# Attention K/Q layout rework (zero-padded key copies, three query chunks, one output row buffer) and a split final RMSNorm tail

A Trainium2 kernel in raw Bass, reviewed for correctness before it was run.

## The reference

~~~python
import math
import jax, jax.numpy as jnp
from jax import lax
import numpy as np
D_MODEL = 1024
BATCH = 1
SEQ = 256
DEPTH = 2
N_MIXERS = 2
N_CONV_LAYERS = (DEPTH + 1) // 2
N_ATTN_LAYERS = DEPTH // 2
D_FF = 2816
CONV_WIDTH = 3
HEAD_DIM = 64
N_Q_HEADS = D_MODEL // HEAD_DIM
N_KV_HEADS = 4
GROUP = N_Q_HEADS // N_KV_HEADS
WINDOW = 128
BLOCK = 128
ROPE_THETA = 10000.0
RMS_EPS = 1e-6
kernel_name = "hybrid_shortconv_swa_sink_macaron"
def rmsnorm(x, g):
    x32 = x.astype(jnp.float32)
    y = x32 * lax.rsqrt(jnp.mean(x32 * x32, axis=-1, keepdims=True) + RMS_EPS)
    return y.astype(x.dtype) * g
def swiglu(x, w_in, w_out):
    gate, up = jnp.split(x @ w_in, 2, axis=-1)
    return (jax.nn.silu(gate) * up) @ w_out
def short_conv_mixer(h, w_in, conv_k, w_out):
    S = h.shape[1]
    gate_b, gate_c, u = jnp.split(h @ w_in, 3, axis=-1)
    z = gate_c * u
    zp = jnp.pad(z, ((0, 0), (CONV_WIDTH - 1, 0), (0, 0)))
    conv = conv_k[0] * zp[:, 0:S]
    for tap in range(1, CONV_WIDTH):
        conv = conv + conv_k[tap] * zp[:, tap:tap + S]
    return (gate_b * conv) @ w_out
def rope_tables(positions, dtype):
    inv_freq = ROPE_THETA ** (-jnp.arange(0, HEAD_DIM, 2, dtype=jnp.float32) / HEAD_DIM)
    ang = positions.astype(jnp.float32)[..., None] * inv_freq
    return jnp.cos(ang)[:, :, None, :].astype(dtype), jnp.sin(ang)[:, :, None, :].astype(dtype)
def apply_rope(t, cos, sin):
    t1, t2 = jnp.split(t, 2, axis=-1)
    return jnp.concatenate([t1 * cos - t2 * sin, t2 * cos + t1 * sin], axis=-1)
def banded_keys(t, nb):
    B = t.shape[0]
    tb = t.reshape(B, nb, BLOCK, N_KV_HEADS, HEAD_DIM)
    prev = jnp.concatenate([jnp.zeros_like(tb[:, :1]), tb[:, :-1]], axis=1)
    return jnp.concatenate([prev, tb], axis=2)
def sliding_window_attention(h, positions, w_qkv, sinks, w_o):
    B, S, _ = h.shape
    nb = S // BLOCK
    qkv = h @ w_qkv
    q, k, v = jnp.split(qkv, [N_Q_HEADS * HEAD_DIM, (N_Q_HEADS + N_KV_HEADS) * HEAD_DIM], axis=-1)
    q = q.reshape(B, S, N_Q_HEADS, HEAD_DIM)
    k = k.reshape(B, S, N_KV_HEADS, HEAD_DIM)
    v = v.reshape(B, S, N_KV_HEADS, HEAD_DIM)
    cos, sin = rope_tables(positions, h.dtype)
    q = apply_rope(q, cos, sin)
    k = apply_rope(k, cos, sin)
    qb = q.reshape(B, nb, BLOCK, N_KV_HEADS, GROUP, HEAD_DIM)
    kw = banded_keys(k, nb)
    vw = banded_keys(v, nb)
    scale = 1.0 / math.sqrt(HEAD_DIM)
    s = jnp.einsum('bnqkgd,bnskd->bnkgqs', qb, kw).astype(jnp.float32) * scale
    qi = jnp.arange(BLOCK)[:, None]
    kj = jnp.arange(2 * BLOCK)[None, :]
    dist = qi + BLOCK - kj
    in_band = (dist >= 0) & (dist < WINDOW)
    blk = jnp.arange(nb)[:, None, None]
    mask = in_band[None] & ((blk > 0) | (kj >= BLOCK)[None])
    s = jnp.where(mask[None, :, None, None], s, jnp.finfo(jnp.float32).min)
    sink = jnp.broadcast_to(sinks.astype(jnp.float32).reshape(1, 1, N_KV_HEADS, GROUP, 1, 1),
                            s.shape[:-1] + (1,))
    p = jax.nn.softmax(jnp.concatenate([s, sink], axis=-1), axis=-1)[..., :-1].astype(h.dtype)
    o = jnp.einsum('bnkgqs,bnskd->bnqkgd', p, vw).reshape(B, S, N_Q_HEADS * HEAD_DIM)
    return o @ w_o
def setup_inputs(seed: int = 0) -> dict:
    key = jax.random.key(seed)
    ks = jax.random.split(key, 20)
    D, F = D_MODEL, D_FF
    qkv_w = (N_Q_HEADS + 2 * N_KV_HEADS) * HEAD_DIM
    def nrm(k, shape, fan_in):
        return jax.random.normal(k, shape, jnp.float32) * (fan_in ** -0.5)
    def gain(k, shape):
        return 1.0 + 0.05 * jax.random.normal(k, shape, jnp.float32)
    x = jax.random.normal(ks[0], (BATCH, SEQ, D), jnp.float32)
    positions = jnp.broadcast_to(jnp.arange(SEQ, dtype=jnp.int32)[None, :], (BATCH, SEQ))
    return {
        "x": x,
        "positions": positions,
        "ln_ff1": gain(ks[1], (DEPTH, D)),
        "w_ff1_in": nrm(ks[2], (DEPTH, D, 2 * F), D),
        "w_ff1_out": nrm(ks[3], (DEPTH, F, D), F),
        "ln_mix": gain(ks[4], (DEPTH, D)),
        "ln_ff2": gain(ks[5], (DEPTH, D)),
        "w_ff2_in": nrm(ks[6], (DEPTH, D, 2 * F), D),
        "w_ff2_out": nrm(ks[7], (DEPTH, F, D), F),
        "conv_w_in": nrm(ks[8], (N_CONV_LAYERS, D, 3 * D), D),
        "conv_kernel": nrm(ks[9], (N_CONV_LAYERS, CONV_WIDTH, D), CONV_WIDTH),
        "conv_w_out": nrm(ks[10], (N_CONV_LAYERS, D, D), D),
        "attn_w_qkv": nrm(ks[11], (N_ATTN_LAYERS, D, qkv_w), D),
        "attn_sinks": 0.5 * jax.random.normal(ks[12], (N_ATTN_LAYERS, N_Q_HEADS), jnp.float32),
        "attn_w_o": nrm(ks[13], (N_ATTN_LAYERS, N_Q_HEADS * HEAD_DIM, D), N_Q_HEADS * HEAD_DIM),
        "ln_final": gain(ks[14], (D,)),
    }
def reference(x, positions, ln_ff1, w_ff1_in, w_ff1_out, ln_mix, ln_ff2, w_ff2_in, w_ff2_out,
              conv_w_in, conv_kernel, conv_w_out, attn_w_qkv, attn_sinks, attn_w_o, ln_final):
    for i in range(DEPTH):
        x = x + 0.5 * swiglu(rmsnorm(x, ln_ff1[i]), w_ff1_in[i], w_ff1_out[i])
        h = rmsnorm(x, ln_mix[i])
        j = i // N_MIXERS
        if i % N_MIXERS == 0:
            x = x + short_conv_mixer(h, conv_w_in[j], conv_kernel[j], conv_w_out[j])
        else:
            x = x + sliding_window_attention(h, positions, attn_w_qkv[j], attn_sinks[j], attn_w_o[j])
        x = x + 0.5 * swiglu(rmsnorm(x, ln_ff2[i]), w_ff2_in[i], w_ff2_out[i])
    return rmsnorm(x, ln_final)
_drawn_inputs = setup_inputs
def setup_inputs(seed=0):
    import zlib
    import numpy as np
    out = dict(_drawn_inputs(seed))
    spreads = {}
    factors = {'attn_sinks': 8.0}
    for name, (base, spread) in spreads.items():
        noise = np.random.default_rng([zlib.crc32(name.encode()), seed]).standard_normal(out[name].shape)
        drawn = base * np.exp(spread * noise) if base else spread * noise
        out[name] = __import__('jax').numpy.asarray(drawn.astype(out[name].dtype))
    for name, factor in factors.items():
        out[name] = (out[name] * factor).astype(out[name].dtype)
    return out
~~~

## The kernel before

This version passed the check below.

Parts that the change does not touch are left out, as marked.

~~~python
from contextlib import ExitStack
import math
import numpy as np
import concourse.bass as bass
from concourse import mybir
F32 = mybir.dt.float32
F32R = mybir.dt.float32r
I32 = mybir.dt.int32
ALU = mybir.AluOpType
ACT = mybir.ActivationFunctionType
AX = mybir.AxisListType
P = 128
D = 1024
SEQ = 256
NT = SEQ // P
KD = D // P
F = 2816
UNIT = 256
NJ = F // UNIT
W = 512
HALF = KD // 2
HD = 64
NKV = 4
NQ = 16
EPS = 1e-6
THETA = 10000.0
NEG = -3.4028234663852886e38
FF, CONV, ATTN = "ff", "conv", "attn"
STAGES = [FF, CONV, FF, FF, ATTN, FF]
IN_UNITS = {FF: NJ, CONV: 3 * D // W, ATTN: (NQ + 2 * NKV) * HD // W}
OUT_UNITS = {FF: NJ, CONV: D // UNIT, ATTN: D // UNIT}
IN_BASE = [sum(IN_UNITS[k] for k in STAGES[:s]) for s in range(len(STAGES) + 1)]
OUT_BASE = [sum(OUT_UNITS[k] for k in STAGES[:s]) for s in range(len(STAGES) + 1)]
FF_INDEX = {0: 0, 2: 1, 3: 2, 5: 3}
WARM_UP = 18
PIECES = 4
LOOP_FROM, LOOP_TURNS = 2, 4
Q = 32
CONV_COLS = [D, 2 * D, D + W, 2 * D + W, 0, W]
ATTN_COLS = [NQ * HD, 0, W]
GAIN_ROWS = len(STAGES) * KD
CONV_ROWS = 3 * KD
# ... lines 43 to 55 left out
    first = 8 * chunk + (0, 1, 4, 5)[r - 2]
    return 1, [first, first + 2]
GROUPS = 12
BATCH_LAST = [1, 5, 7, 11]
def exps_through(g):
    return sum(len(attention_group(n)[1]) for n in range(g + 1))
def late_out_at(n, kt):
    return 4 * (n - 2) + 2 * kt
def rope_writes(n):
    return 4 * n if n <= 2 else 8 + 2 * (n - 2)
def build(nc, x_in, positions, ln_ff1, w_ff1_in, w_ff1_out, ln_mix, ln_ff2, w_ff2_in, w_ff2_out,
          conv_w_in, conv_kernel, conv_w_out, attn_w_qkv, attn_sinks, attn_w_o, ln_final,
          inv_freq, out):
    w_in = {0: w_ff1_in[0], 1: conv_w_in[0], 2: w_ff2_in[0], 3: w_ff1_in[1], 4: attn_w_qkv[0], 5: w_ff2_in[1]}
    w_out = {0: w_ff1_out[0], 1: conv_w_out[0], 2: w_ff2_out[0], 3: w_ff1_out[1], 4: attn_w_o[0], 5: w_ff2_out[1]}
    gains = [ln_ff1, ln_mix, ln_ff2]
    with ExitStack() as ctx:
        def sb(name, shape, dt=F32):
            return ctx.enter_context(nc.sbuf_tensor(name, shape, dt))
        def sem(name):
            return ctx.enter_context(nc.semaphore(name))
# ... lines 77 to 99 left out
        pos_i = sb("pos_i", [P, NT], I32)
        pos_f = sb("pos_f", [P, NT])
        angle = sb("angle", [P, NT, HD // 2])
        turns = sb("turns", [P, NT, HD // 2])
        sin_t = sb("sin_t", [P, NT, HD // 2])
        cos_t = sb("cos_t", [P, NT, HD // 2])
        sq_sum = sb("sq_sum", [P, 2 * 7])
        mean_sq = sb("mean_sq", [P, 2 * 7])
        rstd = sb("rstd", [P, 2 * 7])
        minus_half = sb("minus_half", [P, 1])
        warm = sb("warm", [P, 1])
        row_max = sb("row_max", [P, NT, NQ])
        neg_max = sb("neg_max", [P, NT, NQ])
        sink_arg = sb("sink_arg", [P, NT, NQ])
        sink_exp = sb("sink_exp", [P, NT, NQ])
        prob_sum = sb("prob_sum", [P, NT, NQ])
        denom = sb("denom", [P, NT, NQ])
        inv_denom = sb("inv_denom", [P, NT, NQ])
        silu_buf = gated[:, 0:W].rearrange("p (t n) -> p t n", t=NT)
        hid_buf = gated[:, W:2 * W].rearrange("p (t n) -> p t n", t=NT)
        rope_cos = gated[:, 0:W]
        rope_sin = gated[:, W:2 * W]
        c_tok = scratch[:, 0:1024].rearrange("p (t n) -> p t n", t=NT)
        z_tok = scratch[:, 1024:2048].rearrange("p (t n) -> p t n", t=NT)
        PAD = SEQ + 2
        z_feat = scratch[:, 2048:2048 + KD * PAD].rearrange("p (k n) -> p k n", k=KD)
        conv_at = 2048 + KD * PAD
        conv_buf = scratch[:, conv_at:conv_at + KD * SEQ].rearrange("p (k n) -> p k n", k=KD)
        q_tok = scratch[:, 0:1024].rearrange("p (t n) -> p t n", t=NT)
        kd_tok = scratch[:, 1024:2048].rearrange("p (t n) -> p t n", t=NT)
        o_tok = kd_tok
        v_tok = scratch[:, 2048:2560].rearrange("p (t n) -> p t n", t=NT)
        qT = scratch[:, 2560:4608].rearrange("p (h n) -> p h n", h=NQ // 2)
        kT = scratch[:, 4608:5632].rearrange("p (h n) -> p h n", h=NKV)
        pT = scratch[:, 5632:6656].rearrange("p (s n) -> p s n", s=2)
        hT_f = scratch[:, 6144:6656].rearrange("p (k n) -> p k n", k=2)
        g_fin = scratch[:, 0:D]
        fin = scratch[:, D:3 * D].rearrange("p (t n) -> p t n", t=NT)
        acc = [[ctx.enter_context(nc.psum_tensor(f"acc{t}{h}", [P, W], F32)) for h in range(2)] for t in range(NT)]
        proj = [ctx.enter_context(nc.psum_tensor(f"proj{t}", [P, W], F32)) for t in range(NT)]
        tp = [ctx.enter_context(nc.psum_tensor(f"tp{i}", [P, W], F32)) for i in range(2)]
        tp4 = [b[:, :].rearrange("p (k n) -> p k n", k=HALF) for b in tp]
        scores = [acc[0], proj]
# ... lines 143 to 172 left out
        hT_lo_done = sem("hT_lo_done")
        ident_ready = sem("ident_ready")
        consts_ready = sem("consts_ready")
        cols_ps = sem("cols_ps")
        cols_ready = sem("cols_ready")
        vec_step = sem("vec_step")
        trig_arg = sem("trig_arg")
        trig_ready = sem("trig_ready")
        pads_ready = sem("pads_ready")
        c_ready = sem("c_ready")
        z_ready = sem("z_ready")
        z_ps = sem("z_ps")
        z_feat_ready = sem("z_feat_ready")
        conv_step = sem("conv_step")
        b_ps = sem("b_ps")
        y_f_ready = sem("y_f_ready")
        y_hi_done = sem("y_hi_done")
        y_lo_done = sem("y_lo_done")
        tables_ready = sem("tables_ready")
# ... lines 192 to 200 left out
        exp_done = sem("exp_done")
        sink_arg_ready = sem("sink_arg_ready")
        sink_exp_done = sem("sink_exp_done")
        probT_ps = sem("probT_ps")
        probT_ready = sem("probT_ready")
        pv_done = sem("pv_done")
        den_step = sem("den_step")
        o_ready = sem("o_ready")
        o_ps_T = sem("o_ps_T")
        fin_ready = sem("fin_ready")
        stored = sem("stored")
        def gain_of(m, half):
            layer, which = divmod(m, 3)
            at = (2 * which + layer) * KD + half * HALF
            return cols[:, at:at + HALF].unsqueeze(2).to_broadcast([P, HALF, P])
        block = ctx.enter_context(nc.Block())
        @block.sync
        def _(sp):
            def load_in(u, s, col, up=None, pieces=range(PIECES)):
                src = w_in[s].rearrange("(k p) n -> p k n", p=P)
                for q in pieces:
                    if not isinstance(u, int) or u >= 1:
                        sp.wait_ge(in_lo_done, PIECES * (u - 1) + q + 1)
                    ks = slice(2 * q, 2 * q + 2)
                    if up is None:
                        sp.dma_start(raw_in[:, ks, :], src[:, ks, bass.ds(col, W)]).then_inc(in_landed[q], 32)
                    else:
                        for n, at in enumerate((col, up)):
                            sp.dma_start(raw_in[:, ks, n * UNIT:(n + 1) * UNIT],
                                         src[:, ks, bass.ds(at, UNIT)]).then_inc(in_landed[q], 16)
            def load_out(o, s, row):
                for h in range(2):
                    if not isinstance(o, int) or o >= 1:
                        sp.wait_ge(out_lo_done, 2 * (o - 1) + h + 1)
                    sp.dma_start(raw_out[:, h, :], w_out[s][bass.ds(row + h * P, P), :]).then_inc(out_landed[h], 16)
            def first_in(s):
                if s == len(STAGES):
                    return
                col = {FF: 0, CONV: CONV_COLS[0], ATTN: ATTN_COLS[0]}[STAGES[s]]
                load_in(IN_BASE[s], s, col, F if STAGES[s] == FF else None)
            sp.dma_start(x[:, 0, :], x_in[0, 0:P, :]).then_inc(x_landed[0], 16)
            load_in(0, 0, 0, F, (0, 1))
            sp.dma_start(x[:, 1, :], x_in[0, P:2 * P, :]).then_inc(x_landed[1], 16)
            load_in(0, 0, 0, F, (2, 3))
            load_in(1, 0, UNIT, F + UNIT)
            sp.dma_start(sink[:, :], attn_sinks[0].partition_broadcast(P)).then_inc(pos_landed, 16)
            sp.dma_start(freq[:, :], inv_freq).then_inc(pos_landed, 16)
            with nc.allow_non_contiguous_dma(reason="256 positions, four bytes each"):
                sp.dma_start(pos_i[:, :], positions[0].rearrange("(t p) -> p t", p=P)).then_inc(pos_landed, 16)
            for s, kind in enumerate(STAGES):
                u, o = IN_BASE[s], OUT_BASE[s]
# ... lines 252 to 269 left out
                else:
                    for q in (1, 2):
                        load_in(u + q, s, ATTN_COLS[q])
                    load_out(o, s, 0)
                    load_out(o + 1, s, UNIT)
                    first_in(s + 1)
                    load_out(o + 2, s, 2 * UNIT)
                    load_out(o + 3, s, 3 * UNIT)
                    sp.wait_ge(out_used, OUT_BASE[s + 1])
                    sp.dma_start(g_fin, ln_final.partition_broadcast(P)).then_inc(g_fin_landed, 16)
            sp.wait_ge(fin_ready, 2)
            sp.dma_start(out[0, 0:P, :], fin[:, 0, :]).then_inc(stored, 16)
            for half in range(2):
                part = slice(half * W, (half + 1) * W)
                sp.wait_ge(fin_ready, 2 + half + 1)
                sp.dma_start(out[0, P:2 * P, part], fin[:, 1, part]).then_inc(stored, 16)
            sp.wait_ge(stored, 16 * (NT + 1))
        @block.gpsimd
        def _(pool):
            pool.memset(ident[:, :], 0.0).then_inc(ident_ready, 1)
            pool.wait_ge(ident_ready, 1)
            pool.affine_select(out=ident[:, :], in_=ident[:, :], compare_op=ALU.not_equal, fill=1.0, base=0,
                               pattern=[[-1, P]], channel_multiplier=1).then_inc(ident_ready, 1)
            pool.memset(minus_half[:, :], -0.5).then_inc(consts_ready, 1)
            pool.memset(band[:, :], 0.0).then_inc(consts_ready, 1)
            pool.wait_ge(consts_ready, 2)
            pool.affine_select(out=band[:, :], in_=band[:, :], compare_op=ALU.is_ge, fill=NEG, base=-1,
                               pattern=[[1, 2 * P]], channel_multiplier=-1).then_inc(consts_ready, 1)
            pool.wait_ge(consts_ready, 3)
            pool.affine_select(out=band[:, :], in_=band[:, :], compare_op=ALU.is_ge, fill=NEG, base=P,
                               pattern=[[-1, 2 * P]], channel_multiplier=1).then_inc(consts_ready, 1)
            pool.memset(z_feat[:, :, 0:2], 0.0).then_inc(pads_ready, 1)
            def rope_sums(n):
                heads = NKV if n < 2 else 8
                a = rope_cos[:, 0:heads * HD].rearrange("p (h e d) -> p h e d", h=heads, e=2)
                b = rope_sin[:, 0:heads * HD].rearrange("p (h e d) -> p h e d", h=heads, e=2)
                pool.wait_ge(rope_ab, n + 1)
                if n >= 4:
                    pool.wait_ge(qk_ps, n - 1)
                if n < 2:
                    dst = kd_tok[:, n, :].rearrange("p (h c e d) -> p c h e d", h=heads, c=2, e=2)
                    dsts = [dst[:, 0], dst[:, 1]]
                else:
                    dsts = [q_tok[:, n % 2, :].rearrange("p (h e d) -> p h e d", h=heads, e=2)]
                for to in dsts:
                    pool.tensor_tensor(to[:, :, 0, :], a[:, :, 0, :], b[:, :, 1, :], ALU.subtract).then_inc(rope_out, 1)
                    pool.tensor_tensor(to[:, :, 1, :], a[:, :, 1, :], b[:, :, 0, :], ALU.add).then_inc(rope_out, 1)
            for m in range(len(STAGES) + 1):
                for t in range(NT):
                    i = 2 * m + t
                    pool.wait_ge(sq_ready, i + 1)
                    pool.tensor_scalar(mean_sq[:, i:i + 1], sq_sum[:, i:i + 1], 1.0 / D, EPS,
                                       ALU.mult, ALU.add).then_inc(mean_ready, 1)
                    pool.wait_ge(mean_ready, i + 1)
                    pool.tensor_tensor(rstd[:, i:i + 1], mean_sq[:, i:i + 1], minus_half[:, :],
                                       ALU.pow).then_inc(rstd_ready, 1)
                if m < len(STAGES) and STAGES[m] == ATTN:
                    for n in range(6):
                        rope_sums(n)
        @block.scalar
        def _(act):
            def split_in(u, slot, pieces):
                for q in pieces:
                    act.wait_ge(in_landed[q], 32 * (u + 1))
                    if q == 0 and (not isinstance(u, int) or u >= 2):
                        act.wait_ge(proj_done, 2 * (u - 1))
                    act.activation(in_hi[:, slot, 2 * q:2 * q + 2, :], raw_in[:, 2 * q:2 * q + 2, :],
                                   ACT.Copy).then_inc(in_hi_done, 1)
            def split_out(o, slot, halves=(0, 1)):
                for h in halves:
                    act.wait_ge(out_landed[h], 16 * (o + 1))
                    if h == 0 and (not isinstance(o, int) or o >= 2):
                        act.wait_ge(out_used, o - 1)
                    act.activation(out_hi[:, slot, h, :], raw_out[:, h, :], ACT.Copy).then_inc(out_hi_done, 1)
            def split_late_out(s, n, halves=(0, 1)):
                slot = (IN_BASE[s + 1] - 1) % 2
                for h in halves:
# ... lines 347 to 350 left out
                    act.activation(in_hi[:, slot, k:k + 2, :],
                                   raw_out[:, h, :].rearrange("p (k n) -> p k n", k=2), ACT.Copy).then_inc(out_hi_done, 1)
            def norm_hi(m, t):
                for half in range(2):
                    act.wait_ge(gained, 4 * m + 2 * t + half + 1)
                    act.activation(xT_hi[:, half * HALF:(half + 1) * HALF, t * P:(t + 1) * P],
                                   pair[:, half, :].rearrange("p (k n) -> p k n", k=HALF),
                                   ACT.Copy).then_inc(xT_hi_done, 1)
            def squares(m, t):
                if m == 0:
                    act.wait_ge(x_landed[t], 16)
                else:
                    act.wait_ge(x_ready, 4 * (m - 1) + 2 * t + 2)
                i = 2 * m + t
                if i >= 1:
                    act.wait_ge(sq_ready, i)
                act.activation(gated[:, :], x[:, t, :], ACT.Square, accum_out=sq_sum[:, i:i + 1]).then_inc(sq_ready, 1)
            def silu(c, u, t, first_of=None):
                act.wait_ge(proj_done, 2 * u + t + 1)
                if first_of is not None:
                    act.wait_ge(rstd_ready, 2 * first_of + t + 1)
                    act.wait_ge(sq_ready, 2 * first_of + 2)
                act.activation(silu_buf[:, t, :], proj[t][:, 0:UNIT], ACT.Silu,
# ... lines 374 to 393 left out
            for s, kind in enumerate(STAGES):
# ... lines 395 to 431 left out
                elif kind == CONV:
# ... lines 433 to 446 left out
                    def y_hi_conv(half, t):
                        act.wait_ge(y_f_ready, 2 * half + t + 1)
                        act.activation(y_hi[:, half * HALF:(half + 1) * HALF, t * P:(t + 1) * P],
                                       pair[:, t, :].rearrange("p (k n) -> p k n", k=HALF),
                                       ACT.Copy).then_inc(y_hi_done, 1)
                    def unit(q, pieces):
                        split_in(u + q, (u + q) % 2, pieces)
# ... lines 454 to 481 left out
                else:
                    def v_rows(t):
                        act.wait_ge(proj_done, 2 * u + t + 1)
                        act.wait_ge(rstd_ready, 2 * m + t + 1)
                        act.activation(v_tok[:, t, :], proj[t][:, 256:512], ACT.Copy,
                                       scale=rstd_col[0][:, t:t + 1]).then_inc(v_ready, 1)
                    def qk_out(n):
                        act.wait_ge(qk_ps, n + 1)
                        t = n % 2
                        to = kT[:, :, t * P:(t + 1) * P] if n < 2 else \
                            qT[:, HALF * (n // 2 - 1):HALF * (n // 2), t * P:(t + 1) * P]
                        act.activation(to, tp4[t], ACT.Copy).then_inc(qkT_ready, 1)
                    def exps(g):
                        t, heads = attention_group(g)
                        act.wait_ge(neg_max_ready, g + 1)
                        keys = W // len(heads)
                        for n, h in enumerate(heads):
                            part = pair[:, g % 2, n * keys:(n + 1) * keys]
                            act.activation(part, part, ACT.Exp, bias=neg_max[:, t, h:h + 1],
                                           accum_out=prob_sum[:, t, h:h + 1]).then_inc(exp_done, 1)
                    def sink_exps(b):
                        half, t = divmod(b, 2)
# ... lines 504 to 506 left out
                    def probs_out(g):
                        act.wait_ge(probT_ps, g + 1)
                        if g >= 2:
                            act.wait_ge(pv_done, g - 1)
                        act.activation(pT[:, g % 2, :], pT_ps[g // 6][:, :], ACT.Copy).then_inc(probT_ready, 1)
                    def y_hi_attn(b):
                        act.wait_ge(o_ps_T, b + 1)
                        half, t = divmod(b, 2)
                        act.activation(y_hi[:, half * HALF:(half + 1) * HALF, t * P:(t + 1) * P],
                                       tp4[oT_ps[b]], ACT.Copy).then_inc(y_hi_done, 1)
                    def next_piece(q):
                        split_in(next_u, next_u % 2, (q,))
# ... lines 519 to 564 left out
                    probs_out(9)
                    exps(10)
                    split_late_out(s, 3, (0,))
                    probs_out(10)
                    exps(11)
                    sink_exps(3)
                    split_late_out(s, 3, (1,))
                    probs_out(11)
                    y_hi_attn(3)
                for t in range(NT):
                    if s + 1 < len(STAGES):
                        norm_hi(m + 1, t)
                    squares(m + 1, t)
        @block.vector
        def _(dve):
            steps = [0]
            def step(instruction):
                instruction.then_inc(vec_step, 1)
                steps[0] += 1
                dve.wait_ge(vec_step, steps[0])
            def split_in(u, slot, pieces):
                for q in pieces:
                    dve.wait_ge(in_hi_done, PIECES * u + q + 1)
                    dve.tensor_tensor(in_lo[:, slot, 2 * q:2 * q + 2, :], raw_in[:, 2 * q:2 * q + 2, :],
                                      in_hi[:, slot, 2 * q:2 * q + 2, :].bitcast(F32),
                                      ALU.subtract).then_inc(in_lo_done, 1)
            def split_out(o, slot, halves=(0, 1)):
                for h in halves:
                    dve.wait_ge(out_hi_done, 2 * o + h + 1)
                    dve.tensor_tensor(out_lo[:, slot, h, :], raw_out[:, h, :], out_hi[:, slot, h, :].bitcast(F32),
                                      ALU.subtract).then_inc(out_lo_done, 1)
            def split_late_out(s, n, halves=(0, 1)):
                slot = (IN_BASE[s + 1] - 1) % 2
                for h in halves:
                    dve.wait_ge(out_hi_done, 2 * (OUT_BASE[s] + n) + h + 1)
                    k = late_out_at(n, h)
                    dve.tensor_tensor(in_lo[:, slot, k:k + 2, :],
                                      raw_out[:, h, :].rearrange("p (k n) -> p k n", k=2),
                                      in_hi[:, slot, k:k + 2, :].bitcast(F32),
                                      ALU.subtract).then_inc(out_lo_done, 1)
            def residual(m, t, scale):
                for half in range(2):
                    if t == 0:
                        dve.wait_ge(acc_first, m)
                    elif half == 0 and STAGES[m - 1] == FF:
                        dve.wait_ge(acc_half, FF_INDEX[m - 1] + 1)
                    else:
                        dve.wait_ge(out_used, OUT_BASE[m])
                    part = x[:, t, half * W:(half + 1) * W]
                    dve.scalar_tensor_tensor(out=part, in0=acc[t][half][:, :], scalar=scale, in1=part,
                                             op0=ALU.mult, op1=ALU.add).then_inc(x_ready, 1)
            def norm_lo(m, t):
                norm_gain(m, t)
                norm_rest(m, t)
            def norm_gain(m, t):
                for half in range(2):
# ... lines 621 to 624 left out
                    dve.tensor_tensor(pair[:, half, :].rearrange("p (k n) -> p k n", k=HALF), tp4[half],
                                      gain_of(m, half), ALU.mult).then_inc(gained, 1)
            def norm_rest(m, t):
                for half in range(2):
# ... lines 629 to 631 left out
                    dve.tensor_tensor(xT_lo[:, ks, ts], pair[:, half, :].rearrange("p (k n) -> p k n", k=HALF),
                                      xT_hi[:, ks, ts].bitcast(F32), ALU.subtract).then_inc(xT_lo_done, 1)
            def hidden(c, t, after=None):
                dve.wait_ge(silu_done, 2 * c + t + 1)
                if after is not None:
                    dve.wait_ge(*after)
                dve.scalar_tensor_tensor(out=hid_buf[:, t, :], in0=proj[t][:, UNIT:2 * UNIT],
                                         scalar=rstd_col[0][:, t:t + 1], in1=silu_buf[:, t, :],
                                         op0=ALU.mult, op1=ALU.mult).then_inc(h_ready, 1)
            def move_hidden(c):
                dve.wait_ge(h_ready, 2 * c + 2)
# ... lines 643 to 684 left out
            for s, kind in enumerate(STAGES):
# ... lines 686 to 785 left out
                else:
# ... lines 787 to 800 left out
                    def mask_max(g):
# ... lines 802 to 807 left out
                        dve.scalar_tensor_tensor(out=buf, in0=scores[g // 6][g % 2][:, :].rearrange("p (h n) -> p h n", n=keys),
                                                 scalar=1.0 / math.sqrt(HD),
                                                 in1=band[:, 2 * P - keys:2 * P].unsqueeze(1).to_broadcast([P, len(heads), keys]),
                                                 op0=ALU.mult, op1=ALU.add).then_inc(masked, 1)
                        dve.wait_ge(masked, g + 1)
                        hs = slice(heads[0], heads[-1] + 1, 2)
# ... lines 814 to 817 left out
                    def sink_args(b):
# ... lines 819 to 821 left out
                        dve.tensor_tensor(sink_arg[:, t, hs], neg_max[:, t, hs], neg_sink[:, hs],
                                          ALU.subtract).then_inc(sink_arg_ready, 1)
                    def normalise(b):
                        half, t = divmod(b, 2)
                        hs = slice(8 * half, 8 * half + 8)
                        last = BATCH_LAST[b]
                        dve.wait_ge(exp_done, exps_through(last))
                        dve.wait_ge(sink_exp_done, b + 1)
                        dve.tensor_tensor(denom[:, t, hs], prob_sum[:, t, hs], sink_exp[:, t, hs],
                                          ALU.add).then_inc(den_step, 1)
                        dve.wait_ge(den_step, 2 * b + 1)
                        dve.reciprocal(inv_denom[:, t, hs], denom[:, t, hs]).then_inc(den_step, 1)
                        dve.wait_ge(den_step, 2 * b + 2)
                        dve.wait_ge(pv_done, last + 1)
                        if b >= 2:
                            dve.wait_ge(o_ps_T, b - 1)
                        dve.tensor_tensor(o_tok[:, t, :].rearrange("p (h d) -> p h d", d=HD),
                                          o_ps[half][:, :].rearrange("p (h d) -> p h d", d=HD),
                                          inv_denom[:, t, hs].unsqueeze(2).to_broadcast([P, 8, HD]),
                                          ALU.mult).then_inc(o_ready, 1)
                    def y_lo_attn(b):
                        half, t = divmod(b, 2)
                        ks, ts = slice(half * HALF, (half + 1) * HALF), slice(t * P, (t + 1) * P)
                        dve.wait_ge(y_hi_done, 4 + b + 1)
                        dve.tensor_tensor(y_lo[:, ks, ts], tp4[oT_ps[b]], y_hi[:, ks, ts].bitcast(F32),
                                          ALU.subtract).then_inc(y_lo_done, 1)
                    dve.wait_ge(trig_ready, 2)
                    for t in range(NT):
                        dve.wait_ge(rstd_ready, 2 * m + t + 1)
                        for table in (cos_t, sin_t):
                            dve.tensor_scalar(table[:, t, :], table[:, t, :], rstd_col[0][:, t:t + 1], None,
                                              ALU.mult).then_inc(tables_ready, 1)
                    def next_piece(q):
                        split_in(next_u, next_u % 2, (q,))
# ... lines 856 to 890 left out
                    split_late_out(s, 2, (0,))
                    y_lo_attn(2)
                    mask_max(10)
                    split_late_out(s, 2, (1,))
                    mask_max(11)
                    sink_args(3)
                    split_late_out(s, 3)
                    normalise(3)
                    y_lo_attn(3)
                for t in range(NT):
                    residual(m + 1, t, 0.5 if kind == FF else 1.0)
                    if s + 1 < len(STAGES):
                        norm_lo(m + 1, t)
            dve.wait_ge(g_fin_landed, 16)
            for t in range(NT):
                i = 2 * len(STAGES) + t
                dve.wait_ge(rstd_ready, i + 1)
                for half in range(2):
                    part = slice(half * W, (half + 1) * W)
                    dve.scalar_tensor_tensor(out=fin[:, t, part], in0=x[:, t, part], scalar=rstd[:, i:i + 1],
                                             in1=g_fin[:, part], op0=ALU.mult, op1=ALU.mult).then_inc(fin_ready, 1)
        @block.tensor
        def _(pe):
            def project(m, u, t, slot, ks=range(KD), first=False, fresh=False):
                if 0 in ks and not first and not fresh:
                    pe.wait_ge(in_lo_done, PIECES * (u + 1))
                for k in ks:
                    if first and k % HALF == 0:
                        pe.wait_ge(xT_lo_done, 4 * m + 2 * t + k // HALF + 1)
                    if (fresh or first and t == 0) and k % 2 == 0:
                        pe.wait_ge(in_lo_done, PIECES * u + k // 2 + 1)
# ... lines 922 to 925 left out
                if KD - 1 in ks:
                    last.then_inc(proj_done, 1)
            def down(hi, lo, t, slot, kt, start, stop, passes=(0, 1, 2), late=None, halves=(0, 1)):
                w_hi, w_lo = (out_hi, out_lo) if late is None else (in_hi, in_lo)
                for n in passes:
# ... lines 931 to 938 left out
                return last
            def down_hidden(c, o, t, h_slot, slot, parts=range(6), start=False, stop=False, halves=(0, 1)):
                for part in parts:
                    kt, n = divmod(part, 3)
# ... lines 943 to 954 left out
            def transpose_x(m, t):
                for half in range(2):
                    if m == 0:
                        pe.wait_ge(x_landed[t], 16)
                    else:
                        pe.wait_ge(x_ready, 4 * (m - 1) + 2 * t + half + 1)
                    if t == 1:
                        pe.wait_ge(gained, 4 * m + half + 1)
                    for n in range(HALF):
                        k = half * HALF + n
                        last = pe.transpose(tp[half][:, n * P:(n + 1) * P], x[:, t, k * P:(k + 1) * P], ident[:, :])
                    last.then_inc(xT_ps, 1)
            def transpose_hidden(c):
                pe.wait_ge(h_ready, 2 * c + 2)
                for kt in range(2):
                    for t in range(NT):
                        last = pe.transpose(tp[0][:, kt * SEQ + t * P:kt * SEQ + (t + 1) * P],
                                            hid_buf[:, t, kt * P:(kt + 1) * P], ident[:, :])
                last.then_inc(hT_ps, 1)
            def transpose_rows(rows_of, bank, done):
                for n in range(HALF):
                    last = pe.transpose(tp[bank][:, n * P:(n + 1) * P], rows_of[:, n * P:(n + 1) * P], ident[:, :])
                last.then_inc(done, 1)
            pe.wait_ge(ident_ready, 2)
            transpose_x(0, 0)
            pe.wait_ge(rows_landed, 16 * (len(gains) + 1))
            n_rows = GAIN_ROWS + CONV_ROWS
            pe.transpose(proj[1][:, 0:n_rows], rows[:, :], ident[0:n_rows, 0:n_rows]).then_inc(cols_ps, 1)
            for _ in range(WARM_UP):
                pe.transpose(acc[0][0][:, 0:P], ident[:, :], ident[:, :])
            for s, kind in enumerate(STAGES):
# ... lines 986 to 1062 left out
                else:
# ... lines 1064 to 1066 left out
                            if n == 1:
                                pe.wait_ge(v_ready, t + 1)
                        project(m, u + n, t, (u + n) % 2, ks, fresh=(n == 1 and t == 0))
                    def transpose_qk(n):
                        pe.wait_ge(rope_out, rope_writes(n + 1))
                        if n >= 2:
                            pe.wait_ge(qkT_ready, n - 1)
                        if n >= 4:
                            pe.wait_ge(y_lo_done, 4 + 1)
                        transpose_rows((kd_tok if n < 2 else q_tok)[:, n % 2, :], n % 2, qk_ps)
                    def score(g):
                        t, heads = attention_group(g)
                        keys = W // len(heads)
                        pe.wait_ge(qkT_ready, 3 + t if g < 6 else 5 + t)
                        if g in (6, 7):
                            pe.wait_ge(rope_ab, g - 1)
                        if g >= 2:
                            pe.wait_ge(masked, g - 1)
                        for n, h in enumerate(heads):
                            ps = slice(HD * (h % 2), HD * (h % 2) + HD)
                            last = pe.matmul(scores[g // 6][g % 2][:, n * keys:(n + 1) * keys],
                                             qT[ps, h // 2, t * P:(t + 1) * P], kT[ps, h // 4, 0:keys],
                                             start=True, stop=True)
                        last.then_inc(scores_done, 1)
                    def transpose_probs(g):
                        pe.wait_ge(exp_done, exps_through(g))
                        if g >= 1:
                            pe.wait_ge(probT_ready, g)
                        if g == 9:
                            pe.wait_ge(y_lo_done, 4 + 3)
                        for n in range(HALF):
# ... lines 1098 to 1112 left out
                                                 v_tok[:, b, (h // 4) * HD:(h // 4 + 1) * HD],
                                                 start=(b == 0), stop=(b == blocks - 1))
                        last.then_inc(pv_done, 1)
                    def transpose_o(b):
                        pe.wait_ge(o_ready, b + 1)
                        if b < 2:
                            pe.wait_ge(qkT_ready, 4 if b == 0 else 6)
                        else:
                            pe.wait_ge(probT_ready, 9 if b == 2 else 12)
                        transpose_rows(o_tok[:, b % 2, :], oT_ps[b], o_ps_T)
                    queries(1, 0)
                    transpose_qk(0)
                    queries(1, 1)
                    transpose_qk(1)
                    transpose_qk(2)
                    queries(2, 0, range(0, 2))
                    score(0)
                    score(1)
                    queries(2, 0, range(2, 4))
# ... lines 1132 to 1186 left out
_INS = ["x", "positions", "ln_ff1", "w_ff1_in", "w_ff1_out", "ln_mix", "ln_ff2", "w_ff2_in", "w_ff2_out",
        "conv_w_in", "conv_kernel", "conv_w_out", "attn_w_qkv", "attn_sinks", "attn_w_o", "ln_final"]
def kernel(**inputs):
# ... lines 1190 to 1196 left out
    for name, a in given.items():
        arrays[f"in_{name}"] = a
        args.append(nc.dram_tensor(f"in_{name}", a.shape, mybir.dt.from_np(a.dtype), kind="ExternalInput").ap())
    args.append(nc.dram_tensor("out_0", (1, SEQ, D), F32, kind="ExternalOutput").ap())
# ... lines 1201 to 1204 left out
~~~

## The change

The keys are no longer written twice in token order. They are transposed once and copied into two zero-padded arrays, one for even and one for odd query heads, so each score matmul contracts over all 128 partitions. Three rotating query chunks and a single attention-output buffer pay for the extra key space. The final norm multiplies tile 0 and the left half of tile 1 by the gain as soon as their residual is ready, gathers the last sum of squares in two halves, and shares the remaining work among ScalarE, VectorE, GpSimd and two DMA queues.

~~~diff
--- before.py
+++ after.py
@@ -61,9 +61,11 @@
     return sum(len(attention_group(n)[1]) for n in range(g + 1))
 def late_out_at(n, kt):
     return 4 * (n - 2) + 2 * kt
 def rope_writes(n):
-    return 4 * n if n <= 2 else 8 + 2 * (n - 2)
+    return 2 * n
+def q_chunk(half, t):
+    return (2 * half + t) % 3
 def build(nc, x_in, positions, ln_ff1, w_ff1_in, w_ff1_out, ln_mix, ln_ff2, w_ff2_in, w_ff2_out,
           conv_w_in, conv_kernel, conv_w_out, attn_w_qkv, attn_sinks, attn_w_o, ln_final,
           inv_freq, out):
     w_in = {0: w_ff1_in[0], 1: conv_w_in[0], 2: w_ff2_in[0], 3: w_ff1_in[1], 4: attn_w_qkv[0], 5: w_ff2_in[1]}
@@ -105,8 +107,9 @@
         cos_t = sb("cos_t", [P, NT, HD // 2])
         sq_sum = sb("sq_sum", [P, 2 * 7])
         mean_sq = sb("mean_sq", [P, 2 * 7])
         rstd = sb("rstd", [P, 2 * 7])
+        fin_sq = sb("fin_sq", [P, 3])
         minus_half = sb("minus_half", [P, 1])
         warm = sb("warm", [P, 1])
         row_max = sb("row_max", [P, NT, NQ])
         neg_max = sb("neg_max", [P, NT, NQ])
@@ -125,13 +128,15 @@
         z_feat = scratch[:, 2048:2048 + KD * PAD].rearrange("p (k n) -> p k n", k=KD)
         conv_at = 2048 + KD * PAD
         conv_buf = scratch[:, conv_at:conv_at + KD * SEQ].rearrange("p (k n) -> p k n", k=KD)
         q_tok = scratch[:, 0:1024].rearrange("p (t n) -> p t n", t=NT)
-        kd_tok = scratch[:, 1024:2048].rearrange("p (t n) -> p t n", t=NT)
-        o_tok = kd_tok
-        v_tok = scratch[:, 2048:2560].rearrange("p (t n) -> p t n", t=NT)
-        qT = scratch[:, 2560:4608].rearrange("p (h n) -> p h n", h=NQ // 2)
-        kT = scratch[:, 4608:5632].rearrange("p (h n) -> p h n", h=NKV)
+        k_tok = scratch[:, 1024:1536].rearrange("p (t n) -> p t n", t=NT)
+        o_tok = scratch[:, 1024:1536]
+        v_tok = scratch[:, 1536:2048].rearrange("p (t n) -> p t n", t=NT)
+        qT = scratch[:, 2048:3584].rearrange("p (c h n) -> p c h n", c=3, h=HALF)
+        kT_both = scratch[:, 3584:5632]
+        kT = [scratch[:, 3584:4608].rearrange("p (h n) -> p h n", h=NKV),
+              scratch[:, 4608:5632].rearrange("p (h n) -> p h n", h=NKV)]
         pT = scratch[:, 5632:6656].rearrange("p (s n) -> p s n", s=2)
         hT_f = scratch[:, 6144:6656].rearrange("p (k n) -> p k n", k=2)
         g_fin = scratch[:, 0:D]
         fin = scratch[:, D:3 * D].rearrange("p (t n) -> p t n", t=NT)
@@ -178,8 +183,9 @@
         vec_step = sem("vec_step")
         trig_arg = sem("trig_arg")
         trig_ready = sem("trig_ready")
         pads_ready = sem("pads_ready")
+        k_pads_ready = sem("k_pads_ready")
         c_ready = sem("c_ready")
         z_ready = sem("z_ready")
         z_ps = sem("z_ps")
         z_feat_ready = sem("z_feat_ready")
@@ -206,9 +212,15 @@
         pv_done = sem("pv_done")
         den_step = sem("den_step")
         o_ready = sem("o_ready")
         o_ps_T = sem("o_ps_T")
-        fin_ready = sem("fin_ready")
+        xg_ready = sem("xg_ready")
+        fin_sq_ready = sem("fin_sq_ready")
+        fin_eps_ready = sem("fin_eps_ready")
+        fin_rstd_ready = sem("fin_rstd_ready")
+        fin_first = sem("fin_first")
+        fin_left = sem("fin_left")
+        fin_right = sem("fin_right")
         stored = sem("stored")
         def gain_of(m, half):
             layer, which = divmod(m, 3)
             at = (2 * which + layer) * KD + half * HALF
@@ -276,14 +288,12 @@
                     load_out(o + 2, s, 2 * UNIT)
                     load_out(o + 3, s, 3 * UNIT)
                     sp.wait_ge(out_used, OUT_BASE[s + 1])
                     sp.dma_start(g_fin, ln_final.partition_broadcast(P)).then_inc(g_fin_landed, 16)
-            sp.wait_ge(fin_ready, 2)
+            sp.wait_ge(fin_first, 1)
             sp.dma_start(out[0, 0:P, :], fin[:, 0, :]).then_inc(stored, 16)
-            for half in range(2):
-                part = slice(half * W, (half + 1) * W)
-                sp.wait_ge(fin_ready, 2 + half + 1)
-                sp.dma_start(out[0, P:2 * P, part], fin[:, 1, part]).then_inc(stored, 16)
+            sp.wait_ge(fin_right, 1)
+            sp.dma_start(out[0, P:2 * P, W:D], fin[:, 1, W:D]).then_inc(stored, 16)
             sp.wait_ge(stored, 16 * (NT + 1))
         @block.gpsimd
         def _(pool):
             pool.memset(ident[:, :], 0.0).then_inc(ident_ready, 1)
@@ -305,28 +315,36 @@
                 b = rope_sin[:, 0:heads * HD].rearrange("p (h e d) -> p h e d", h=heads, e=2)
                 pool.wait_ge(rope_ab, n + 1)
                 if n >= 4:
                     pool.wait_ge(qk_ps, n - 1)
-                if n < 2:
-                    dst = kd_tok[:, n, :].rearrange("p (h c e d) -> p c h e d", h=heads, c=2, e=2)
-                    dsts = [dst[:, 0], dst[:, 1]]
-                else:
-                    dsts = [q_tok[:, n % 2, :].rearrange("p (h e d) -> p h e d", h=heads, e=2)]
-                for to in dsts:
-                    pool.tensor_tensor(to[:, :, 0, :], a[:, :, 0, :], b[:, :, 1, :], ALU.subtract).then_inc(rope_out, 1)
-                    pool.tensor_tensor(to[:, :, 1, :], a[:, :, 1, :], b[:, :, 0, :], ALU.add).then_inc(rope_out, 1)
+                tok = k_tok[:, n, :] if n < 2 else q_tok[:, n % 2, :]
+                to = tok.rearrange("p (h e d) -> p h e d", h=heads, e=2)
+                pool.tensor_tensor(to[:, :, 0, :], a[:, :, 0, :], b[:, :, 1, :], ALU.subtract).then_inc(rope_out, 1)
+                pool.tensor_tensor(to[:, :, 1, :], a[:, :, 1, :], b[:, :, 0, :], ALU.add).then_inc(rope_out, 1)
             for m in range(len(STAGES) + 1):
-                for t in range(NT):
+                for t in range(NT if m < len(STAGES) else 1):
                     i = 2 * m + t
                     pool.wait_ge(sq_ready, i + 1)
                     pool.tensor_scalar(mean_sq[:, i:i + 1], sq_sum[:, i:i + 1], 1.0 / D, EPS,
                                        ALU.mult, ALU.add).then_inc(mean_ready, 1)
                     pool.wait_ge(mean_ready, i + 1)
                     pool.tensor_tensor(rstd[:, i:i + 1], mean_sq[:, i:i + 1], minus_half[:, :],
                                        ALU.pow).then_inc(rstd_ready, 1)
+                if m + 1 < len(STAGES) and STAGES[m + 1] == ATTN:
+                    pool.memset(kT_both, 0.0).then_inc(k_pads_ready, 1)
                 if m < len(STAGES) and STAGES[m] == ATTN:
                     for n in range(6):
                         rope_sums(n)
+            last = 2 * len(STAGES) + 1
+            pool.wait_ge(fin_sq_ready, 1)
+            pool.tensor_scalar(fin_sq[:, 2:3], fin_sq[:, 0:1], EPS, None, ALU.add).then_inc(fin_eps_ready, 1)
+            pool.wait_ge(fin_eps_ready, 1)
+            pool.wait_ge(fin_sq_ready, 2)
+            pool.tensor_scalar(mean_sq[:, last:last + 1], fin_sq[:, 1:2], fin_sq[:, 2:3], None,
+                               ALU.add).then_inc(fin_eps_ready, 1)
+            pool.wait_ge(fin_eps_ready, 2)
+            pool.tensor_tensor(rstd[:, last:last + 1], mean_sq[:, last:last + 1], minus_half[:, :],
+                               ALU.pow).then_inc(fin_rstd_ready, 1)
         @block.scalar
         def _(act):
             def split_in(u, slot, pieces):
                 for q in pieces:
@@ -487,11 +505,18 @@
                                        scale=rstd_col[0][:, t:t + 1]).then_inc(v_ready, 1)
                     def qk_out(n):
                         act.wait_ge(qk_ps, n + 1)
                         t = n % 2
-                        to = kT[:, :, t * P:(t + 1) * P] if n < 2 else \
-                            qT[:, HALF * (n // 2 - 1):HALF * (n // 2), t * P:(t + 1) * P]
-                        act.activation(to, tp4[t], ACT.Copy).then_inc(qkT_ready, 1)
+                        if n >= 2:
+                            act.activation(qT[:, q_chunk(n // 2 - 1, t), :, :], tp4[t], ACT.Copy).then_inc(qkT_ready, 1)
+                            return
+                        if n == 0:
+                            act.wait_ge(k_pads_ready, 1)
+                        for to in range(2):
+                            for of in range(2):
+                                last = act.activation(kT[to][to * HD:(to + 1) * HD, of::2, t * P:(t + 1) * P],
+                                                      tp4[t][of * HD:(of + 1) * HD, 0:2, :], ACT.Copy)
+                        last.then_inc(qkT_ready, 1)
                     def exps(g):
                         t, heads = attention_group(g)
                         act.wait_ge(neg_max_ready, g + 1)
                         keys = W // len(heads)
@@ -570,12 +595,29 @@
                     sink_exps(3)
                     split_late_out(s, 3, (1,))
                     probs_out(11)
                     y_hi_attn(3)
-                for t in range(NT):
-                    if s + 1 < len(STAGES):
+                if s + 1 < len(STAGES):
+                    for t in range(NT):
                         norm_hi(m + 1, t)
-                    squares(m + 1, t)
+                        squares(m + 1, t)
+            last = len(STAGES)
+            squares(last, 0)
+            act.wait_ge(rstd_ready, 2 * last + 1)
+            act.wait_ge(xg_ready, 1)
+            act.activation(fin[:, 0, :], fin[:, 0, :], ACT.Copy, scale=rstd[:, 2 * last:2 * last + 1]).then_inc(fin_first, 1)
+            act.wait_ge(sq_ready, 2 * last + 1)
+            for half in range(2):
+                part = slice(half * W, (half + 1) * W)
+                act.wait_ge(x_ready, 4 * (last - 1) + 2 + half + 1)
+                act.activation(gated[:, part], x[:, 1, part], ACT.Square, scale=1.0 / math.sqrt(D),
+                               accum_out=fin_sq[:, half:half + 1]).then_inc(fin_sq_ready, 1)
+            act.wait_ge(fin_rstd_ready, 1)
+            act.wait_ge(xg_ready, 2)
+            act.activation(fin[:, 1, 0:W], fin[:, 1, 0:W], ACT.Copy,
+                           scale=rstd[:, 2 * last + 1:2 * last + 2]).then_inc(fin_left, 1)
+            act.wait_ge(fin_left, 1)
+            act.dma_start(out[0, P:2 * P, 0:W], fin[:, 1, 0:W]).then_inc(stored, 16)
         @block.vector
         def _(dve):
             steps = [0]
             def step(instruction):
@@ -601,10 +643,10 @@
                     dve.tensor_tensor(in_lo[:, slot, k:k + 2, :],
                                       raw_out[:, h, :].rearrange("p (k n) -> p k n", k=2),
                                       in_hi[:, slot, k:k + 2, :].bitcast(F32),
                                       ALU.subtract).then_inc(out_lo_done, 1)
-            def residual(m, t, scale):
-                for half in range(2):
+            def residual(m, t, scale, halves=(0, 1)):
+                for half in halves:
                     if t == 0:
                         dve.wait_ge(acc_first, m)
                     elif half == 0 and STAGES[m - 1] == FF:
                         dve.wait_ge(acc_half, FF_INDEX[m - 1] + 1)
@@ -832,11 +874,11 @@
                         dve.wait_ge(den_step, 2 * b + 1)
                         dve.reciprocal(inv_denom[:, t, hs], denom[:, t, hs]).then_inc(den_step, 1)
                         dve.wait_ge(den_step, 2 * b + 2)
                         dve.wait_ge(pv_done, last + 1)
-                        if b >= 2:
-                            dve.wait_ge(o_ps_T, b - 1)
-                        dve.tensor_tensor(o_tok[:, t, :].rearrange("p (h d) -> p h d", d=HD),
+                        if b >= 1:
+                            dve.wait_ge(o_ps_T, b)
+                        dve.tensor_tensor(o_tok.rearrange("p (h d) -> p h d", d=HD),
                                           o_ps[half][:, :].rearrange("p (h d) -> p h d", d=HD),
                                           inv_denom[:, t, hs].unsqueeze(2).to_broadcast([P, 8, HD]),
                                           ALU.mult).then_inc(o_ready, 1)
                     def y_lo_attn(b):
@@ -896,20 +938,25 @@
                     sink_args(3)
                     split_late_out(s, 3)
                     normalise(3)
                     y_lo_attn(3)
-                for t in range(NT):
-                    residual(m + 1, t, 0.5 if kind == FF else 1.0)
-                    if s + 1 < len(STAGES):
+                if s + 1 < len(STAGES):
+                    for t in range(NT):
+                        residual(m + 1, t, 0.5 if kind == FF else 1.0)
                         norm_lo(m + 1, t)
+            last = len(STAGES)
+            residual(last, 0, 0.5)
             dve.wait_ge(g_fin_landed, 16)
-            for t in range(NT):
-                i = 2 * len(STAGES) + t
-                dve.wait_ge(rstd_ready, i + 1)
-                for half in range(2):
-                    part = slice(half * W, (half + 1) * W)
-                    dve.scalar_tensor_tensor(out=fin[:, t, part], in0=x[:, t, part], scalar=rstd[:, i:i + 1],
-                                             in1=g_fin[:, part], op0=ALU.mult, op1=ALU.mult).then_inc(fin_ready, 1)
+            dve.wait_ge(x_ready, 4 * (last - 1) + 2)
+            dve.tensor_tensor(fin[:, 0, :], x[:, 0, :], g_fin, ALU.mult).then_inc(xg_ready, 1)
+            residual(last, 1, 0.5, (0,))
+            dve.wait_ge(x_ready, 4 * (last - 1) + 3)
+            dve.tensor_tensor(fin[:, 1, 0:W], x[:, 1, 0:W], g_fin[:, 0:W], ALU.mult).then_inc(xg_ready, 1)
+            residual(last, 1, 0.5, (1,))
+            rstd_last = rstd[:, 2 * last + 1:2 * last + 2]
+            dve.wait_ge(fin_rstd_ready, 1)
+            dve.scalar_tensor_tensor(out=fin[:, 1, W:D], in0=x[:, 1, W:D], scalar=rstd_last,
+                                     in1=g_fin[:, W:D], op0=ALU.mult, op1=ALU.mult).then_inc(fin_right, 1)
         @block.tensor
         def _(pe):
             def project(m, u, t, slot, ks=range(KD), first=False, fresh=False):
                 if 0 in ks and not first and not fresh:
@@ -970,10 +1017,10 @@
                     for t in range(NT):
                         last = pe.transpose(tp[0][:, kt * SEQ + t * P:kt * SEQ + (t + 1) * P],
                                             hid_buf[:, t, kt * P:(kt + 1) * P], ident[:, :])
                 last.then_inc(hT_ps, 1)
-            def transpose_rows(rows_of, bank, done):
-                for n in range(HALF):
+            def transpose_rows(rows_of, bank, done, blocks=HALF):
+                for n in range(blocks):
                     last = pe.transpose(tp[bank][:, n * P:(n + 1) * P], rows_of[:, n * P:(n + 1) * P], ident[:, :])
                 last.then_inc(done, 1)
             pe.wait_ge(ident_ready, 2)
             transpose_x(0, 0)
@@ -1072,9 +1119,12 @@
                         if n >= 2:
                             pe.wait_ge(qkT_ready, n - 1)
                         if n >= 4:
                             pe.wait_ge(y_lo_done, 4 + 1)
-                        transpose_rows((kd_tok if n < 2 else q_tok)[:, n % 2, :], n % 2, qk_ps)
+                        if n < 2:
+                            transpose_rows(k_tok[:, n, :], n, qk_ps, 2)
+                        else:
+                            transpose_rows(q_tok[:, n % 2, :], n % 2, qk_ps)
                     def score(g):
                         t, heads = attention_group(g)
                         keys = W // len(heads)
                         pe.wait_ge(qkT_ready, 3 + t if g < 6 else 5 + t)
@@ -1082,11 +1132,10 @@
                             pe.wait_ge(rope_ab, g - 1)
                         if g >= 2:
                             pe.wait_ge(masked, g - 1)
                         for n, h in enumerate(heads):
-                            ps = slice(HD * (h % 2), HD * (h % 2) + HD)
                             last = pe.matmul(scores[g // 6][g % 2][:, n * keys:(n + 1) * keys],
-                                             qT[ps, h // 2, t * P:(t + 1) * P], kT[ps, h // 4, 0:keys],
+                                             qT[:, q_chunk(h // 8, t), h % 8 // 2, :], kT[h % 2][:, h // 4, 0:keys],
                                              start=True, stop=True)
                         last.then_inc(scores_done, 1)
                     def transpose_probs(g):
                         pe.wait_ge(exp_done, exps_through(g))
@@ -1118,9 +1167,9 @@
                         if b < 2:
                             pe.wait_ge(qkT_ready, 4 if b == 0 else 6)
                         else:
                             pe.wait_ge(probT_ready, 9 if b == 2 else 12)
-                        transpose_rows(o_tok[:, b % 2, :], oT_ps[b], o_ps_T)
+                        transpose_rows(o_tok, oT_ps[b], o_ps_T)
                     queries(1, 0)
                     transpose_qk(0)
                     queries(1, 1)
                     transpose_qk(1)
~~~

## The check

The check is the build for the chip, then a run in the instruction-level simulator with its race detector on. The run must end, and the outputs must be finite and agree with the reference within bounds. The ways it can end:

A. it passes
B. a data race: two accesses to the same memory (SBUF, PSUM or DRAM) that nothing orders, a PSUM bank conflict among them
C. a semaphore race: a wait that different increments can meet, or an increment or clear that is not ordered with a wait and can change what the wait sees
D. deadlock or hang: instructions wait on each other for ever, whether the build finds the cycle, the simulator stops, or the run times out
E. NaN or inf turns up in an output or on the way
F. wrong values: finite, but they differ from the reference by more than the check allows
G. a read of memory that was never written or still holds another tile's data, or an access out of bounds
H. the build refuses the kernel: no space, an operand or instruction that the hardware rules do not allow, or a check of the builder such as low-precision accumulation
I. the chip stops the program with an error

## The review, before the run

**Scratch map.** q_tok is 0:1024, k_tok and o_tok share 1024:1536, v_tok is 1536:2048, qT is 2048:3584, the two kT arrays are 3584:5632, and pT starts at 5632. The only alias among these is o_tok over k_tok. `normalise(0)` writes it after `pv_done` 2, and PE read k_tok in `transpose_qk(0)` and `transpose_qk(1)` long before that.

**Key padding.** Pool clears `kT_both` at m=3, after `sq_ready` 8. That count follows `x_ready` 12, so the conv stage that used z_feat and conv_buf (2048:6160) is finished. The FF buffer hT_f is at 6144:6656, outside the cleared range. ACT waits `k_pads_ready` before its first key copy, and PE reads keys only after `qkT_ready`.

**Key copies.** Transpose block j holds KV heads 2j and 2j+1 in partitions 0-63 and 64-127. `tp4[t][of*HD:(of+1)*HD, 0:2, :]` is therefore heads of and of+2, which matches `of::2`; both shapes are [64, 2, 128]. The partition moves are between starts 0 and 64. The four copies write disjoint bytes. Only the last increments, which is sound because ScalarE is strict FIFO. `qkT_ready` still rises by one per n.

**Scores.** Head h sits in block `h % 8 // 2`, in the partition half given by h%2. `kT[h % 2]` is zero in the other half, so the 128-row product equals the old 64-row one. Every qT row in use is written, so no zero multiplies NaN.

**Query ring.** The chunks for n=2..5 are 0, 1, 2, 0. Chunk 0 is rewritten by `qk_out(5)`, which needs `qk_ps` 6. `transpose_qk(5)` waits for `y_lo_done` 5, hence batch 0 is complete and scores 0 and 1 have read the chunk.

**Rope counts.** Each n now makes two increments and `rope_writes(n)` is 2n; `transpose_qk(n)` waits 2(n+1). q_tok reuse still waits `qk_ps` n-1.

**Single o_tok: the place deserving least trust.** `normalise(b)` now waits `o_ps_T` b, so `transpose_o(b-1)` must be reachable without later VectorE work.
- b=1: `transpose_qk(4)` waits on `y_lo_attn(0)`, so `transpose_o(0)` precedes it and `score(6)` on PE.
- b=3: `y_lo_attn(2)` precedes `normalise(3)` on VectorE and already needs `o_ps_T` 3.
- b=2: `transpose_o(1)` needs only `normalise(1)` and `qkT_ready` 6. The order around `pv(7)` is not shown; a cycle would need PE to wait before `transpose_o(1)` on VectorE work placed after `normalise(2)`, which the group pipeline makes unlikely.

**Final sums.** `squares(6,0)` raises `sq_ready` to 13, and Pool's shortened loop makes `rstd_ready` 13, which ACT waits for. The last tile's halves wait `x_ready` 23 and 24, the exact values from `residual(last, 1, …)`. The gated rewrite waits `sq_ready` 13. The scale 1/32 squared is 1/1024, so the two accumulators plus EPS give the mean. Pool guards each of its own dependencies with `fin_eps_ready` 1 and 2.

**Final writes.** The in-place ACT scaling waits `xg_ready` 1 and 2. VectorE's last instruction reads x ordered through `fin_rstd_ready`, which follows `x_ready` 24. The three output regions are disjoint. fin lies at 1024:3072, whose attention users ended in stage 4; g_fin is waited for before its first use.

**Stores.** Two SP DMAs and one ACT DMA add 48, and SP waits 16*(NT+1)=48. All three are needed, so sharing `stored` across queues is harmless. ACT waits `fin_left` before its own DMA. No cycle exists in the tail.

**Space, operands and numerics.** fin_sq adds 12 bytes of data per partition. The scalar-pointer forms of `tensor_scalar` and of `Copy` with a scale already appear in the kernel. Multiplying by the gain before rstd changes rounding only.

Chances: A 0.80, B 0.05, C 0.01, D 0.06, E 0.01, F 0.02, G 0.01, H 0.03, I 0.01.
Forecast: A

## The result

The version passed the check. It also gave the right result on a Trainium2 chip.

## Why

The outcome is a pass with the race detector on, and a right result on the chip. No run with a part left out is shown, so each slip named below is reasoned from the code and was not run.

**Zero padding of the keys.** The score product now contracts over all 128 rows, so the half of each `kT` array that belongs to the other head parity must be zero.
- Pool clears it at m=3 with `pool.memset(kT_both, 0.0)`, after the wait for `sq_ready` 8. `squares(3, 1)` waits `x_ready` 12, so the conv stage's users of that scratch are finished.
- ACT waits `act.wait_ge(k_pads_ready, 1)` before its first key copy. Without that wait, the clear would still precede the copies through Pool's program order, by way of `rope_out` and `qk_ps`.
- Without the clear, old conv data could be multiplied by the other head's queries and give finite wrong scores.

**Key head mapping.** Transposed block j holds heads 2j and 2j+1 in the two partition halves. `tp4[t][of * HD:(of + 1) * HD, 0:2, :]` therefore yields heads `of` and `of + 2`, which is what `of::2` names. A contiguous slice such as `0:2` would have matched in shape and put head 2 in the place of head 1.

**Three query chunks.** `q_chunk` gives 0, 1, 2, 0 for n=2 to 5, so only chunk 0 is written twice.
- Its second write, in `qk_out(5)`, waits `qk_ps` 6.
- `transpose_qk(5)` waits `y_lo_done` 5, which implies that batch 0 is complete, and scores 0 and 1 with it.
- With two chunks, chunk 1 would be rewritten as well.

**Rope counts.** Six calls now give 12 increments, and `rope_writes(6)` is 12. The old formula would have asked for 16 in `transpose_qk(5)`, which is never reached.

**One attention-output buffer.** `normalise(b)` writes `o_tok` after `dve.wait_ge(o_ps_T, b)`, when all earlier transposes have read it. A wait for `b - 1` would not by itself keep batch b from overwriting rows that PE may still be reading.
- For b=1, `transpose_qk(4)` already waits for `y_lo_attn(0)`, which lies beyond `transpose_o(0)`.
- For b=3, `y_lo_attn(2)` stands before `normalise(3)` on VectorE and already needs the third transpose.
- For b=2, the PE order between the groups is in lines left out. The completed run shows that there is no cycle, but the printed code alone does not.

**The last sum of squares.** The two halves wait `x_ready` 23 and 24 and accumulate into separate columns of `fin_sq`. The scale 1/32, squared, is 1/1024, so their sum plus EPS is the argument of the power. Pool waits `fin_eps_ready` 1 and then 2 between its dependent steps. Dropping the scale would leave the sum 1024 times too large.

**Final writes and stores.** ACT scales in place only after `xg_ready` 1 and 2. VectorE's last multiply waits `fin_rstd_ready`, which follows `x_ready` 24. The stores cover disjoint parts of `out`, and each follows its own semaphore: `fin_first`, `fin_right` or `fin_left`. Three DMAs add 48 to `stored`, which equals `16 * (NT + 1)`.

The evidence does not settle how much slack the left-out engine orders have, or whether the change is faster.

## On a chip

A simulator pass leaves open whether hardware orders dependent instructions on one engine as the simulator does; the Trainium skill's "GPSIMD Engine Reference" says program order alone does not hold one Q7 core back until another has finished. Here the code puts semaphore waits between the dependent Pool steps of the tail, and the one chip result reported was right; nothing shown speaks of repeated runs.

## The review in hindsight

The forecast was right. What decided it was closing each reuse with a count: `q_chunk` giving 0, 1, 2, 0, `rope_writes(n)` at 2n, `o_ps_T` b before `normalise(b)`, and the 48 on `stored`.

The single `o_tok` was fairly named as the least trusted place. Its b=2 case hung on lines that are left out, so "which the group pipeline makes unlikely" was a judgement and was worded as one. The run then showed that no cycle exists.

One real flaw is in the operand check: "The scalar-pointer forms of `tensor_scalar` and of `Copy` with a scale already appear in the kernel." The printed `tensor_scalar` with a pointer scalar, for the rope tables, runs on VectorE. The new one, with `fin_sq[:, 2:3]`, runs on GpSimd, where the printed earlier call uses only the immediates `1.0 / D` and `EPS`. The printed precedent therefore did not cover the engine. The builder accepted the form, so the conclusion stood.

The partition-shifting ACT copies were noted as "between starts 0 and 64" without a stated ground for their being allowed. The pass supplied it.

## What to carry to other kernels

When two buffers become one, raise the writer's wait to cover the most recent reader, then check that this reader can be reached without work that stands after the writer. When a contraction is widened by zero padding, check that the clear comes after the last old user, that it is ordered before the first fill, and that the other operand is written in every row. When increments per step change, recompute every wait on that count, and the last one against the total. When an operand form is called safe by precedent, check that the precedent is on the same engine.
